# A change to a kernel

A Trainium2 kernel in raw Bass. Each change is traced through the code before it is run; then its result is given, and at the end why.

## The inputs

From the reference program:

~~~python
D_MODEL = 1024
BATCH = 1
SEQ = 256
DEPTH = 2
CHUNK = 64
QBLK = 128
A_HEADS = 4
A_DQK = 64
A_DV = 2 * A_DQK
B_HEADS = 4
B_DH = 128
C_HEADS = 4
C_DK = 128
C_DV = 256
ROPE_BASE = 10000.0
N_BRANCH = 3
D_FF = 2816
CONV_W = 3
LN_EPS = 1e-5
ALPHA = (2 * DEPTH) ** 0.25
BETA = (8 * DEPTH) ** -0.25
SPLITS = (A_HEADS * 2 * A_DQK, A_HEADS * 2 * A_DQK, A_HEADS * A_DV,
          B_HEADS * B_DH, B_HEADS * B_DH, B_HEADS * B_DH, B_HEADS,
          C_HEADS * C_DK, C_HEADS * C_DK, C_HEADS * C_DV, C_HEADS * C_DV,
          N_BRANCH * D_MODEL)
D_IN = int(sum(SPLITS))
SPLIT_IDX = tuple(int(v) for v in np.cumsum(SPLITS)[:-1])
N_MIXERS = 2
N_EVEN = (DEPTH + 1) // 2
N_ODD = DEPTH // 2
ALPHA_2 = (2.0 * DEPTH) ** 0.25
BETA_INIT = (8.0 * DEPTH) ** -0.25
GDN_K_HEADS = 4
GDN_V_HEADS = 8
GDN_HEAD_K = 128
GDN_HEAD_V = 128
GDN_KDIM = GDN_K_HEADS * GDN_HEAD_K
GDN_VDIM = GDN_V_HEADS * GDN_HEAD_V
GDN_CONV = 4
GDN_CHUNK = 64
GDN_QKV = 2 * GDN_KDIM + GDN_VDIM
def setup_inputs(seed=0):
    out = dict(first_inputs(seed))
    for name, value in second_inputs(seed + 1).items():
        if name != "x":
            out[name + "_2"] = value
    return out
def setup_inputs(seed=0):
    import zlib
    import numpy as np
    out = dict(_drawn_inputs(seed))
    spreads = {}
    factors = {'b_in': 4.112,
     'lam_q1': 43.81,
     'lam_k1': 5.207,
     'lam_q2': 8.0,
     'lam_k2': 5.32,
     'g_diff': 8.0,
     'g_ret': 8.0,
     'b_conv': 8.0,
     'a_norm_w_2': 18.332,
     'b_b_in_2': 5.057,
     'b_sinks_2': 8.0,
     'rel_bias_2': 3.052}
    for name, (base, spread) in spreads.items():
        noise = np.random.default_rng([zlib.crc32(name.encode()), seed]).standard_normal(out[name].shape)
        drawn = base * np.exp(spread * noise) if base else spread * noise
        out[name] = __import__('jax').numpy.asarray(drawn.astype(out[name].dtype))
    for name, factor in factors.items():
        out[name] = (out[name] * factor).astype(out[name].dtype)
    return out
~~~

## The kernel

This version passes the check below. Parts that the changes do not touch are left out, as marked.

~~~python
from contextlib import ExitStack
import math
import numpy as np
import concourse.bass as bass
from concourse import mybir
ALU = mybir.AluOpType
ACT = mybir.ActivationFunctionType
F32 = mybir.dt.float32
F32R = mybir.dt.float32r
AX = mybir.AxisListType.X
P = 128
S = 256
NT = S // P
D = 1024
KD = D // P
DEPTH = 2
# ... lines 17 to 27 left out
WQ_HEADS, WKV_HEADS, WD = 16, 2, 64
# ... lines 29 to 31 left out
NE = 8
FFE = 3584
NEG = -1.0e30
LAYERS = tuple(f"layer{l}" for l in range(DEPTH))
# ... lines 36 to 39 left out
def _halves(kind, n, halves=2):
# ... lines 41 to 43 left out
FRONT_SUMS = (2, 1, 3)
# ... lines 45 to 47 left out
        kind, c = ("A", n) if n < 3 else ("B", n - 3)
# ... lines 49 to 58 left out
NEXT = (2, 3, 0, 1)
W_LOADS = {
# ... lines 61 to 69 left out
ADA_LOADS = {part: [w for w in loads if w[0] == "next" or w[0] == "ada" and w[1] > 3] for part, loads in W_LOADS.items()}
# ... lines 71 to 75 left out
    rows = [("A", 0), ("adac", 0), ("lam", 0), ("ada", 4), ("A", 1), ("ada", 5), ("A", 2)]
    rows = rows if l else [("adac", 0)] + [r for r in rows if r[0] != "adac"]
# ... lines 78 to 90 left out
HALF = 2048
W_WIDTH = {"bf": 32, "ba": 128, "router": 64}
W_SLOTS, R_SLOTS, BANKS = 4, 4, 8
E_SLOTS, E_OVER, E_HIGHS = 9, 7, 6
# ... lines 95 to 183 left out
    half = C_DK // 2
# ... lines 185 to 206 left out
class Pass:
    def __init__(self, part, turn=None):
        self.part, self.turn = part, turn
    def value(self, per, k):
        for part, times in PASSES:
            if part == self.part:
                break
            assert times is not None or not per.get(part, 0)
            k += (times or 0) * per.get(part, 0)
        step = per.get(self.part, 0)
        return k if self.turn is None or step == 0 else self.turn * step + k
class Signal:
    def __init__(self, sem, name):
        self.sem, self.name, self.per, self.seen = sem, name, GIVEN.get(name, {}), {}
    def event(self, at):
        self.seen[at.part] = self.seen.get(at.part, 0) + 1
        return self.sem, 1
    def nth(self, at, k):
        return self.sem, at.value(self.per, k)
    def last(self, at):
        return self.nth(at, self.seen[at.part])
class Ring:
    def __init__(self, n, filled, freed, unit, order, count, start=None):
        self.n, self.filled, self.freed, self.unit = n, filled, freed, unit
        self.order, self.count, self.start = order, count, start or {}
# ... lines 232 to 235 left out
        slot = (i + self.start.get(at.part, 0)) % self.n
        return slot, i // self.n, self.users(slot)
    def slot(self, at, name):
        return self.place(at, name)[0]
    def vacant(self, at, name):
        slot, before, per = self.place(at, name)
        return self.freed[slot], at.value(per, before + 1)
    def fills(self, at, name):
        return self.filled[self.slot(at, name)], self.unit
    def full(self, at, name):
        slot, before, per = self.place(at, name)
        v = at.value(per, before + 1)
        return self.filled[slot], v * self.unit
    def part(self, at, name, k):
        sem, v = self.full(at, name)
        return sem, v - (self.unit - k) if k < self.unit else v
    def frees(self, at, name):
        return self.freed[self.slot(at, name)], 1
    def vacated(self, at, name):
        slot, before, per = self.place(at, name)
        return self.freed[slot], at.value(per, before + 2)
class Banks(Ring):
    def vacant(self, at, name):
        self.order[at.part].append(name)
        return super().vacant(at, name)
class Stream:
    def __init__(self, filled, freed, raised, lowered):
        self.filled, self.freed, self.raised, self.lowered = filled, freed, raised, lowered
    def slot(self, e, j):
        return (e * E_LOADS + j) % E_SLOTS if isinstance(e, int) else j % E_OVER
# ... lines 266 to 273 left out
    def vacant(self, e, j):
        return self.freed[self.slot(e, j)], self.turn(e, j, 1)
    def frees(self, e, j):
        return self.freed[self.slot(e, j)], 1
    def vacated(self, e, j):
        return self.freed[self.slot(e, j)], self.turn(e, j, 2)
    def fills(self, e, j):
        return self.filled[self.slot(e, j)], 16
    def full(self, e, j):
        return self.filled[self.slot(e, j)], self.turn(e, j, 1) * 16
# ... lines 284 to 287 left out
class Steps:
    def __init__(self):
        self.n, self.at = 0, None
    def count(self):
        self.n += 1
        return self.n
    def enter(self, part, turn=None):
        self.at, self.n = Pass(part, turn), 0
def program(nc, ins, out):
    ctx = ExitStack()
    with ctx:
        def sb(name, shape):
            return ctx.enter_context(nc.sbuf_tensor(name, shape, F32))
        def sem(name):
            return ctx.enter_context(nc.semaphore(name))
# ... lines 303 to 336 left out
        work = sb("work", [P, 1024])
# ... lines 338 to 344 left out
        spread = nc.dram_tensor("spread", (WQ_HEADS, P, 384), F32, kind="Internal").ap()
# ... lines 346 to 367 left out
        ada_acc = mod[:, 0:2, :]
# ... lines 369 to 381 left out
        ada_slots = view(18448, 2, HALF)
# ... lines 383 to 407 left out
        relrow = view(5632, 384)
        wbias = view(11776, WQ_HEADS, S)
# ... lines 410 to 445 left out
        csil = small[:, 226:234]
# ... lines 447 to 451 left out
        weights = Ring(W_SLOTS, [sem(f"weights_in{i}") for i in range(W_SLOTS)],
                       [sem(f"weights_freed{i}") for i in range(W_SLOTS)], 16, RING_LOADS,
                       {p: len(n) for p, n in RING_LOADS.items()}, RING_START)
        stream = Stream([sem(f"expert_in{i}") for i in range(E_SLOTS)],
                        [sem(f"expert_freed{i}") for i in range(E_SLOTS)],
                        sem("expert_raised"), sem("expert_lowered"))
# ... lines 458 to 485 left out
        def high_vacant(at, w):
            i = SPLIT[at.part].index(w)
            if i >= 2:
                return weights.vacated(at, SPLIT[at.part][i - 2])
            before = PASSES[[p for p, _ in PASSES].index(at.part) - 1][0]
            return weights.vacated(Pass(before), SPLIT[before][i - 2]) if SPLIT[before] else (weights.freed[i], 1)
        def raw(at, w):
            return W[:, weights.slot(at, w), :]
        def lows(at, w):
            return W_low[:, weights.slot(at, w), :]
        adas = Ring(2, [sem(f"ada_in{i}") for i in range(2)], [sem(f"ada_used{i}") for i in range(2)], 16,
                    ADA_LOADS, {p: len(n) for p, n in ADA_LOADS.items()})
        main_highs = Ring(2, [sem(f"high_ready{i}") for i in range(2)],
                          [sem(f"high_used{i}") for i in range(2)], 2, SPLIT,
                          {p: len(n) for p, n in SPLIT.items()})
        rows = Ring(R_SLOTS, [sem(f"rows_in{i}") for i in range(R_SLOTS)],
                    [sem(f"rows_freed{i}") for i in range(R_SLOTS)], 16, R_LOADS,
                    {p: len(n) for p, n in R_LOADS.items()})
        psum = Banks(BANKS, [sem(f"product_done{i}") for i in range(BANKS)],
                    [sem(f"bank_freed{i}") for i in range(BANKS)], 1, {p: [] for p, _ in PASSES}, JOBS)
# ... lines 506 to 511 stand in the diff
        ada_ready = sig("ada_ready")
        mod_ready = sig("mod_ready")
        c_silu = sig("c_silu")
        h_ready = sig("h_ready")
# ... lines 516 to 541 left out
        bias_made = sig("bias_made")
# ... lines 543 to 545 left out
        block = ctx.enter_context(nc.Block())
        @block.sync
        def _(sp):
            def load_weight(at, name, src):
                sp.wait_ge(*weights.vacant(at, name))
                n = W_WIDTH.get(name[0], HALF)
                sp.dma_start(raw(at, name)[:, 0:n], src[:, 0:n]).then_inc(*weights.fills(at, name))
# ... lines 553 to 583 left out
            def first_inputs():
                sp.dma_start(x[:, :, :], ins["x"].rearrange("(t p) d -> p t d", p=P)).then_inc(x_in, 16)
            def more_constants():
                sp.wait_ge(consts_in, 16)
                sp.dma_start(consts[:, 2 * P:], ins["constants"][:, 2 * P:]).then_inc(consts_in, 16)
            sp.dma_start(csil, ins["c_columns"]).then_inc(c_in, 16)
            sp.dma_start(consts[:, 0:2 * P], ins["constants"][:, 0:2 * P]).then_inc(consts_in, 16)
            for l in range(DEPTH):
                at = Pass(LAYERS[l])
                after = {("out", 0, 1): [("conv", 0)],
# ... lines 594 to 606 left out
            after = {("ba", 0, 0): [("lnc", 0), ("gconv", 0), ("gpar", 0)],
# ... lines 608 to 615 left out
            def load_expert(turn, j, e):
                sp.wait_ge(*stream.vacant(turn, j))
                sp.dma_start(expert_raw(turn, j), src[e, j]).then_inc(*stream.fills(turn, j))
            sp.wait_ge(*group_split.nth(at, 20))
            for e in range(NE):
                for j in range(E_LOADS):
                    if e == 0 and 3 <= j < 7:
                        sp.wait_ge(weights.freed[j - 3], Pass(EXPERTS[0]).value(weights.users(j - 3), 1))
# ... lines 624 to 627 left out
            sp.wait_ge(*plan_ready.nth(Pass(EXPERTS[0]), 1))
            n_over = sp.value_load(plan[0:1, 0:1], min_val=0, max_val=OVER)
            with sp.If(n_over):
                with sp.Fori(0, n_over) as i:
                    e = sp.value_load(plan[0:1, bass.ds(1 + i, 1)], min_val=0, max_val=NE - 1)
                    for j in range(E_LOADS):
                        load_expert(i, j, e)
            sp.wait_ge(stream.freed[8], stream.uses(8) + 1)
            at = Pass("end")
            for name in R_LOADS["end"]:
                load_row(at, name, row_source(at, name))
            for n in range(2):
                half = slice(n * 512, (n + 1) * 512)
# ... lines 641 to 667 stand in the diff
            at = None
            used = []
            def hand_back():
                while used:
                    w, job = used.pop()
                    pe.wait_ge(*psum.full(at, job))
                    pe.nop().then_inc(*weights.frees(at, w))
# ... lines 675 to 680 left out
            def chunk(name, w, src, kt, width, after=None, by_token=False):
                halves = (kt * width + HALF - 1) // HALF
                each = kt // halves
                for half in range(halves):
                    quarter = 2 * SPLIT[at.part].index(w + (half,)) + 1
# ... lines 686 to 688 left out
                    if half == 0:
                        acc = []
# ... lines 691 to 693 left out
                    for t in range(NT):
                        for k in range(each):
                            kk = half * each + k
                            if after is not None and k % 4 == 0:
                                group = t * 2 + kk // 4 if by_token else kk // 4 * NT + t
                                pe.wait_ge(*group_split.nth(at, after + group + 1))
# ... lines 700 to 709 left out
                    else:
                        last.then_inc(*weights.frees(at, w + (half,)))
# ... lines 712 to 716 left out
            def narrow(name, src, n, after=None):
                w, job = name + (0,), name + ("rows",)
                pe.wait_ge(*low_ready.nth(at, 2 * SPLIT[at.part].index(w) + 2))
# ... lines 720 to 722 left out
                for k in range(KD):
                    if after is not None and k % 4 == 0:
                        pe.wait_ge(*group_split.nth(at, after + 3 + k // 4))
# ... lines 726 to 738 left out
            def transposes(name, src, tiles, signal, first, waits_each=1, halves_each=0, by=None, quarters=None):
                hand_back()
                for q in quarters or range((tiles + 3) // 4):
                    for t in range(NT):
                        if signal is not None:
                            pe.wait_ge(*signal.nth(by or at, first + t * waits_each + q * halves_each))
# ... lines 745 to 786 left out
            def down(hid, tiles, between=lambda c: None):
                hand_back()
                jobs = [("down", t, n) for t in range(NT) for n in range(2)]
                acc = []
# ... lines 791 to 793 left out
                def row(k, j):
                    _, t, n = jobs[j]
# ... lines 796 to 819 left out
            def ada_first(c):
                pe.wait_ge(*psum.vacant(at, ("ada", c)))
                bank = banks[psum.slot(at, ("ada", c))]
                for half in range(2):
                    w = ("ada", c, half)
                    pe.wait_ge(*weights.full(at, w))
# ... lines 826 to 832 left out
                    if half == 0:
                        last.then_inc(*weights.frees(at, w))
# ... lines 835 to 837 left out
            def front_column(c):
                pe.wait_ge(*ada_ready.nth(at, FRONT_SUMS.index(c) + 1))
# ... lines 840 to 844 left out
            def ada_column(c):
                pe.wait_ge(*ada_ready.nth(at, c + 1 - ada_from))
                pe.wait_ge(*psum.vacant(at, ("ada", c)))
                bank = banks[psum.slot(at, ("ada", c))]
                for i in range(4):
                    a_ = c % 2 * 512 + i * P
                    last = mm(bank[:, i:i + 1], work[:, a_:a_ + P], ones[:, 0:1], start=True, stop=True)
                last.then_inc(*psum.fills(at, ("ada", c)))
            def ada_row(c):
                pe.wait_ge(*ada_ready.nth(at, c + 1 - ada_from))
# ... lines 855 to 858 left out
            def next_column(m):
                pe.wait_ge(*ada_ready.nth(at, 12 - ada_from + m + 1))
# ... lines 861 to 880 left out
            def attend_T(kind, h_, t, u, maps, src=None):
                hand_back()
                pe.wait_ge(*(probs if kind == "A" else exped).nth(at, u + 1))
# ... lines 884 to 902 left out
            pe.wait_ge(*c_silu.nth(Pass("start"), 1))
            for l in range(DEPTH):
                at = Pass(LAYERS[l])
                ada_from = 4 if l else 4 - len(FRONT_SUMS)
                if l:
                    norm_transposes("hT", 1, by=Pass(LAYERS[l - 1]))
                else:
# ... lines 910 to 912 left out
                    transposes("hT", x, KD, None, 0)
                    for c in FRONT_SUMS:
                        front_column(c)
# ... lines 916 to 924 stand in the diff
                narrow(("bf", 0), hTs, 4)
                def background():
                    for c in range(6):
                        yield from chunk(("C", c), ("C", c), hTs, KD, 512)
                    for c in range(6):
                        yield from chunk(("gate", c), ("gate", c), hTs, KD, 512)
                bg = background()
# ... lines 932 to 938 stand in the diff
                def scores_a(u):
                    h_, t = divmod(u, NT)
                    attend("A", h_, t, aT[:, h_, :], aT[:, 4 + h_, :], 2)
# ... lines 942 to 944 left out
                scores_a(0)
                for h_ in range(A_HEADS):
                    for t in range(NT):
# ... lines 948 to 956 stand in the diff
                            attend_out("A", ph, pt, u - 1, lambda m, kt: zA[:, kt, 1024 + ph * P:1024 + (ph + 1) * P], 1)
                        u += 1
                next(bg)
# ... lines 960 to 962 left out
                attend_out("A", 3, 1, u - 1, lambda m, kt: zA[:, kt, 1024 + 3 * P:1024 + 4 * P], 1)
# ... lines 964 to 1003 left out
                for _ in bg:
# ... lines 1005 to 1013 left out
                transposes("mT", mix, KD, h_ready, 1, 1, NT, quarters=(0,))
                run(c)
                transposes("mT", mix, KD, h_ready, 1, 1, NT, quarters=(1,))
                for n in range(2):
                    run(chunk(("out", n), ("out", n), mixTs, KD, 512, None if n else 12))
                norm_transposes("h2T", 0)
                def between_up(j):
                    if j == 12:
                        ada_row(10)
# ... lines 1023 to 1029 stand in the diff
            at = Pass("middle")
            norm_transposes("gxT", 1, by=Pass(LAYERS[-1]))
            narrow(("ba", 0), hTs, 16, 0)
            def qkv(i):
                quarter = 2 * SPLIT["middle"].index(("qkv", i, 0)) + 1
# ... lines 1035 to 1351 left out
            def expert(e, gather_next):
                done = []
                def hand_back_slot():
                    while done:
                        j, job = done.pop()
                        pe.wait_ge(*psum.full(at, job))
                        pe.nop().then_inc(*stream.frees(e, j))
# ... lines 1359 to 1366 left out
                for c in range(n):
                    pe.wait_ge(*psum.vacant(at, ("up", c)))
                    bank = banks[psum.slot(at, ("up", c))]
                    for half in range(2):
                        j = 2 * c + half
                        pe.wait_ge(*stream.is_lowered(e, j))
# ... lines 1373 to 1379 left out
                        if half == 0:
                            last.then_inc(*stream.frees(e, j))
# ... lines 1382 to 1395 left out
                acc = []
# ... lines 1397 to 1399 left out
                for k in range(FFE // P):
                    c, i = divmod(k, 2)
                    j = 2 * n + c
                    if i == 0:
                        pe.wait_ge(*stream.is_lowered(e, j))
# ... lines 1405 to 1415 left out
                    if i == 1 and k < FFE // P - 1:
                        last.then_inc(*stream.frees(e, j))
# ... lines 1418 to 1435 left out
            for e in range(NE - 1):
                at = Pass(EXPERTS[e])
                expert(e, True)
                chosen()
            at = Pass(EXPERTS[-1])
            expert(NE - 1, False)
            pe.wait_ge(*plan_ready.nth(Pass(EXPERTS[0]), 1))
            n_over = pe.value_load(plan[0:1, 0:1], min_val=0, max_val=OVER)
            with pe.If(n_over):
                with pe.Fori(0, n_over) as i:
                    at = Pass("over", i)
# ... lines 1447 to 1452 stand in the diff
            do = nc.scalar.activation
            def evacuate(jobs, dst, signal, scale=None):
                for job in jobs:
# ... lines 1456 to 1467 left out
            def raise_weight(at, w):
                if (at.part, w) not in EARLY:
                    act.wait_ge(*high_vacant(at, w))
                act.wait_ge(*weights.full(at, w))
                width = W_WIDTH.get(w[0], HALF)
                for cols in (slice(0, width // 2), slice(width // 2, width)):
                    do(high_slot(at, w)[:, cols], raw(at, w)[:, cols],
                       ACT.Copy).then_inc(main_highs.filled[main_highs.slot(at, w)], 1)
# ... lines 1476 to 1912 left out
            act.wait_ge(*plan_ready.nth(Pass(EXPERTS[0]), 1))
# ... lines 1914 to 1923 left out
        def _(dve):
            v = Steps()
            V = nc.vector
            tt, ts, stt = V.tensor_tensor, V.tensor_scalar, V.scalar_tensor_tensor
            def add_row(job, r, dst, width=512, plus=None):
                dve.wait_ge(*psum.full(v.at, job))
                bank = banks[psum.slot(v.at, job)]
                if plus is None:
                    tt(dst, bank[:, 0:width], r[:, 0:width], ALU.add).then_inc(*psum.frees(v.at, job))
                    dve.wait_ge(*psum.vacated(v.at, job))
                else:
                    stt(dst, bank[:, 0:width], plus, r[:, 0:width], ALU.add, ALU.add).then_inc(*psum.frees(v.at, job))
                    dve.wait_ge(*psum.vacated(v.at, job))
            def lower_weight(at, w):
                width = W_WIDTH.get(w[0], HALF)
                for n, cols in enumerate((slice(0, width // 2), slice(width // 2, width))):
                    dve.wait_ge(*main_highs.part(at, w, n + 1))
                    tt(lows(at, w)[:, cols], raw(at, w)[:, cols], high_slot(at, w)[:, cols].bitcast(F32),
                       ALU.subtract).then_inc(*low_ready.event(at))
            def low(n):
                for _ in range(n):
                    lower_weight(v.at, next(state["split"]))
# ... lines 1946 to 1948 left out
            def shifted(name, scale, shift, between=lambda q: None):
                for q in range(2):
# ... lines 1951 to 1957 left out
                    for t in range(NT):
# ... lines 1959 to 1961 left out
                        tt(hT_low[:, f, cols], hT[:, f, cols], hT_high[:, f, cols].bitcast(F32), ALU.subtract
                           ).then_inc(*group_split.event(v.at))
                    between(q)
            def lower_slot(e, j):
                dve.wait_ge(*stream.is_raised(e, j))
                tt(expert_low(e, j), expert_raw(e, j), expert_high(j).bitcast(F32), ALU.subtract
                   ).then_inc(stream.lowered, 1)
            def low_tiles(name, n, dst, first=0):
                for q in range(first, n):
                    for t in range(NT):
# ... lines 1972 to 1981 left out
                        dve.nop().then_inc(*group_split.event(v.at))
            def front_sum(c):
                acc = front_acc[c]
                for f in range(KD):
                    w = ("ada", c, f // 4)
                    if f % 4 == 0:
                        dve.wait_ge(*weights.full(v.at, w))
                    part = raw(v.at, w)[:, f % 4 * 512:(f % 4 + 1) * 512]
                    if f == 0:
                        i = ts(acc, part, csil[:, 0:1], None, ALU.mult)
                    else:
                        i = stt(acc, part, csil[:, f:f + 1], acc, ALU.mult, ALU.add)
                    i.then_inc(dve_done, 1)
                    dve.wait_ge(dve_done, v.count())
# ... lines 1996 to 2044 stand in the diff
                bank = banks[psum.slot(v.at, ("next", m))]
                d = modc[:, 4 * c:4 * c + 4]
                stt(d, bank[:, 0:4], 1.0 if c in (2, 3) else 0.0, d, ALU.add, ALU.add
                    ).then_inc(*psum.frees(v.at, ("next", m)))
                dve.wait_ge(*psum.vacated(v.at, ("next", m)))
            def fold(g, b, sh, sc, to):
# ... lines 2051 to 2054 left out
                tt(modc[:, to + 8:to + 16], modc[:, to + 8:to + 16], modc[:, sh:sh + 8], ALU.add).then_inc(dve_done, 1)
                dve.wait_ge(dve_done, v.count())
            def ada_in(c):
                if c in (4, 5, 10, 11):
                    dve.wait_ge(*rows.full(v.at, ("ada", c)))
                    r = R[:, rows.slot(v.at, ("ada", c)), :]
                    add_row(("ada", c), r, mod[:, (4, 5, 10, 11).index(c), :])
                    dve.nop().then_inc(*rows.frees(v.at, ("ada", c)))
                    return
                dve.wait_ge(*psum.full(v.at, ("ada", c)))
                bank = banks[psum.slot(v.at, ("ada", c))]
                n = (c if c < 4 else c - 2) * 4
                m = modc[:, n:n + 4]
                if c == 0:
                    tt(m, bank[:, 4:8], m, ALU.add).then_inc(dve_done, 1)
                    dve.wait_ge(dve_done, v.count())
                stt(m, bank[:, 0:4], 1.0 if c in (2, 3, 8, 9) else 0.0, m, ALU.add, ALU.add
                    ).then_inc(*psum.frees(v.at, ("ada", c)))
                dve.wait_ge(*psum.vacated(v.at, ("ada", c)))
# ... lines 2074 to 2088 left out
            def stat(t):
                V.bn_aggr(meanvar[:, t, :], stats[:, 2 * t:2 * t + 2, :]).then_inc(dve_done, 1)
                dve.wait_ge(dve_done, v.count())
                ts(inv[:, t:t + 1], meanvar[:, t, 1:2], EPS, None, ALU.add).then_inc(*var_ready.event(v.at))
# ... lines 2093 to 2110 left out
            def scale_x(at, name, n, signal=None):
# ... lines 2112 to 2116 left out
                tt(half, half, g.unsqueeze(1).to_broadcast([P, NT, 512]), ALU.mult).then_inc(*rows.frees(at, (name, f"g{n}")))
                dve.wait_ge(*rows.vacated(at, (name, f"g{n}")))
                tt(half, half, b.unsqueeze(1).to_broadcast([P, NT, 512]), ALU.add).then_inc(*rows.frees(at, (name, f"b{n}")))
# ... lines 2120 to 2122 left out
            def residual(jobs, gate, alpha, last=True):
                for job in jobs:
# ... lines 2125 to 2128 left out
                    if gate is None:
                        stt(dst, dst, alpha, bank[:, :], ALU.mult, ALU.add).then_inc(*psum.frees(v.at, job))
                        dve.wait_ge(*psum.vacated(v.at, job))
                    else:
                        tt(work[:, 0:512], bank[:, :], mod[:, gate + n, :], ALU.mult).then_inc(*psum.frees(v.at, job))
                        dve.wait_ge(*psum.vacated(v.at, job))
                        stt(dst, dst, alpha, work[:, 0:512], ALU.mult, ALU.add).then_inc(dve_done, 1)
# ... lines 2136 to 2186 left out
            def hidden_conv(n, hid, taps, between):
# ... lines 2188 to 2199 left out
                for j in range(n):
# ... lines 2201 to 2204 left out
                    stt(c[:, 1:S], u[:, 0:S - 1], taps[:, n + j:n + j + 1], c[:, 1:S], ALU.mult, ALU.add).then_inc(dve_done, 1)
                    dve.wait_ge(dve_done, v.count())
                    stt(c[:, 2:S], u[:, 0:S - 2], taps[:, j:j + 1], c[:, 2:S], ALU.mult, ALU.add).then_inc(*hid_pre.event(v.at))
# ... lines 2208 to 2216 left out
            def mask(kind, h_, t, u, maps, scale, bias):
                K = (t + 1) * P
                b = u % 2
                for m in range(maps):
# ... lines 2221 to 2223 left out
                    stt(scores[:, b, m, 0:K], bank[:, 0:K], scale, bias(m, K), ALU.mult, ALU.add).then_inc(*psum.frees(v.at, job))
# ... lines 2225 to 2233 left out
            for l in range(DEPTH):
# ... lines 2235 to 2273 left out
                def take_chunk(kind, c, dst, signal):
                    dve.wait_ge(*rows.full(v.at, (kind, c)))
                    r = R[:, rows.slot(v.at, (kind, c)), :]
                    for t in range(NT):
                        add_row((kind, c, t), r, dst(t))
# ... lines 2279 to 2298 stand in the diff
                                      ).then_inc(*rows.frees(v.at, ("adac", 0)))
                        dve.wait_ge(*rows.vacated(v.at, ("adac", 0)))
# ... lines 2301 to 2307 stand in the diff
                tt(logf[:, 0:8].rearrange("p (t h) -> p t h", t=NT),
                   banks[psum.slot(v.at, ("bf", 0))][:, 0:8].rearrange("p (t h) -> p t h", t=NT),
                   r[:, 0:4].unsqueeze(1).to_broadcast([P, NT, 4]), ALU.add).then_inc(*psum.frees(v.at, ("bf", 0)))
# ... lines 2311 to 2317 stand in the diff
                        r = R[:, rows.slot(v.at, (kind, c)), :]
                        for t in range(NT):
                            add_row((kind, c, t), r, dst(t))
                        dve.nop().then_inc(*rows.frees(v.at, (kind, c)))
# ... lines 2322 to 2325 left out
                    for c in range(6):
                        part = (zCqk, zCv, zCg)[c // 2]
                        one("C", c, lambda t: part[:, t, (c % 2) * 512:(c % 2 + 1) * 512])
                        yield
                    for c in range(6):
                        g = (gA, gB, gC)[c // 2]
                        one("gate", c, lambda t: g[:, t, (c % 2) * 512:(c % 2 + 1) * 512])
                        yield
# ... lines 2334 to 2350 left out
                def log_forget():
                    stt(t8, f8, -1.0, f8, ALU.mult, ALU.min).then_inc(dve_done, 1)
# ... lines 2353 to 2356 left out
                    ts(t8, t8, 1.0, None, ALU.add).then_inc(dve_done, 1)
# ... lines 2358 to 2361 left out
                    stt(f8, f8, 0.0, t8, ALU.min, ALU.subtract).then_inc(dve_done, 1)
# ... lines 2363 to 2365 left out
                def spread_forget():
                    for t in range(NT):
                        V.tensor_copy(forget[:, t, :, :], f3[:, t, :].unsqueeze(2).to_broadcast([P, B_HEADS, S])).then_inc(dve_done, 1)
# ... lines 2369 to 2380 left out
                def mask_a(u):
                    mask("A", u // NT, u % NT, u, 2, A_DQK ** -0.5, lambda m, K: blocks[:, 2 * P - K:2 * P])
# ... lines 2383 to 2385 left out
                for u in range(8):
# ... lines 2387 to 2394 left out
                    dve.wait_ge(dve_done, v.count())
                    ts(scores[:, b, 1, 0:K], scores[:, b, 1, 0:K], rsum[:, b, 1:2], None, ALU.mult).then_inc(dve_done, 1)
                    dve.wait_ge(dve_done, v.count())
# ... lines 2398 to 2411 stand in the diff
                    if u == 4:
                        fold(32, 40, 16, 24, 64)
                    if u == 5:
# ... lines 2415 to 2418 left out
                def sums_a():
                    for t in range(NT):
                        sq = work[:, 0:512]
# ... lines 2422 to 2425 left out
                        if t == NT - 1:
                            ts(invs, invs, 1.0 / P, EPS, ALU.mult, ALU.add).then_inc(*var_ready.event(v.at))
                            dve.wait_ge(*var_ready.last(v.at))
                def scale_a():
# ... lines 2430 to 2432 left out
                    for t in range(NT):
                        ya = yA[:, t, :].rearrange("p (h f) -> p h f", h=A_HEADS)
                        tt(ya, ya, invs[:, 4 * t:4 * t + 4].unsqueeze(2).to_broadcast([P, A_HEADS, P]), ALU.mult).then_inc(dve_done, 1)
                        dve.wait_ge(dve_done, v.count())
                        stt(yA[:, t, :], yA[:, t, :], lam[:, 3:4], g, ALU.mult, ALU.mult).then_inc(*y_ready.event(v.at))
                        dve.wait_ge(*y_ready.last(v.at))
                    dve.nop().then_inc(*rows.frees(v.at, ("gdiff", 0)))
                def rotate(t, s):
# ... lines 2441 to 2455 left out
                    tt(t2, w[0], w[2], ALU.add).then_inc(dve_done, 1)
# ... lines 2457 to 2511 left out
                ts(invs, meanvar[:, 0:8, 1], EPS, None, ALU.add).then_inc(*var_ready.event(v.at))
# ... lines 2513 to 2534 left out
                def gated(b_, n, signal=None):
                    g = (gA, gB, gC)[b_]
                    for t in range(NT):
# ... lines 2538 to 2544 left out
                        else:
                            tt(work[:, 0:512], bank[:, :], g[:, t, cols], ALU.mult).then_inc(*psum.frees(v.at, job))
# ... lines 2547 to 2565 left out
                gated(2, 0, h_ready)
# ... lines 2567 to 2569 left out
                gated(2, 1, h_ready)
# ... lines 2571 to 2577 left out
                def keep_taps(q):
                    if q == 0:
                        dve.wait_ge(*rows.full(v.at, ("conv", 0)))
                        V.tensor_copy(taps_kept[:, :], R[:, rows.slot(v.at, ("conv", 0)), 0:88]
                                      ).then_inc(*rows.frees(v.at, ("conv", 0)))
                        dve.wait_ge(*rows.vacated(v.at, ("conv", 0)))
# ... lines 2584 to 2611 stand in the diff
                    fold(48, 56, 0, 8, 80)
                low_next(LAYERS[l + 1] if l + 1 < DEPTH else "middle", 1)
                residual(DOWN, 2, ALPHA)
                second_norm()
# ... lines 2616 to 2619 left out
            v.enter("middle")
            state["std"], state["group"], state["split"] = 0, 0, iter(SPLIT["middle"][1:])
            shifted_rows("gxT", modc[:, 48:56], modc[:, 56:64], lambda q: low(q))
            for n in range(2):
                scale_x(Pass(LAYERS[-1]), "ln2", n)
# ... lines 2625 to 2642 left out
            stt(t16, decays, -1.0, decays, ALU.mult, ALU.min).then_inc(*g_gate.event(v.at))
# ... lines 2644 to 2653 left out
            def spread_decays(t):
                V.tensor_copy(gplus[t], spread8(d16[:, t, :]))
                ts(gminus[t], spread8(d16[:, t, :]), -1.0, None, ALU.mult).then_inc(*g_spread.event(v.at))
# ... lines 2657 to 2665 left out
            for n, p in enumerate(QKV):
# ... lines 2667 to 2682 left out
                if n == 1:
                    dve.wait_ge(*g_gated.nth(v.at, 1))
                    ts(t16, t16, 1.0, None, ALU.add).then_inc(*g_gate.event(v.at))
                    low(1)
                if n == 2:
                    dve.wait_ge(*g_gated.nth(v.at, 2))
                    stt(decays, decays, 0.0, t16, ALU.max, ALU.add).then_inc(dve_done, 1)
# ... lines 2690 to 2756 left out
            def first(t):
# ... lines 2758 to 3044 left out
            V.tensor_copy(work[:, 0:3 * NE], bank[:, 0:3 * NE]).then_inc(*psum.frees(v.at, ("count", 0)))
# ... lines 3046 to 3050 left out
            index = const("slots")
# ... lines 3052 to 3065 left out
            def list_over():
                more, number = work[:, 64:64 + NE], work[:, 72:72 + NE]
# ... lines 3068 to 3234 left out
    at = 0
# ... lines 3236 to 3247 left out
        ada = _columns(i["w_ada"][l])
# ... lines 3249 to 3329 left out
def kernel(**inputs):
# ... lines 3331 to 3334 left out
    ins = {n: nc.dram_tensor("in_" + n, a.shape, F32, kind="ExternalInput").ap() for n, a in arrays.items()}
# ... lines 3336 to 3339 left out
~~~

## The check

Each version is built for the chip and then run in the instruction-level simulator with its race detector on. The run must end, and the outputs must be finite and agree with the reference within bounds. A version can fail by a data race, a semaphore race, a deadlock, NaN or inf, wrong values, a read of memory that it has not written, or a refusal by the build. The simulator fills memory that was never written with NaN and refuses most reads of bytes that still belong to an earlier tile. The race detector takes semaphore waits and drains, with what follows from them, as order. Queue order serves between TensorE's matmuls and transposes, except in the row-tile case below; on another engine it does not order a compute instruction's write after an earlier compute instruction's read, whatever the distance. It also counts as data races, when nothing orders them, two engines on one PSUM bank and 32-partition quadrant, reads included; two matmuls from different row tiles of one tiling mode into one bank and quadrant; and two Pool instructions in which different Q7 cores both read or both write the same 16 partitions, the cores being counted from each operand's start partition. A wait on an engine's compute instruction covers its earlier compute instructions. Most reads of SBUF or PSUM bytes last written under another tensor's name are refused, padding included.

## Change 1, to the kernel above

~~~diff
--- before.py
+++ after.py
@@ -506,6 +506,7 @@
         consts_in, x_in, c_in = sem("consts_in"), sem("x_in"), sem("c_in")
         out_written, bias_out, bias_in = sem("out_written"), sem("bias_out"), sem("bias_in")
         pe_step, act_done, dve_done = sem("pe_step"), sem("act_done"), sem("dve_done")
+        pool_done = sem("pool_done")
         low_ready = sig("low_ready")
         group_high = sig("group_high")
         group_split = sig("group_split")
@@ -641,27 +642,6 @@
                 sp.wait_ge(*h_ready.nth(at, n + 1))
                 sp.dma_start(out.rearrange("(t p) d -> p t d", p=P)[:, :, half], x[:, :, half]).then_inc(out_written, 16)
             sp.wait_ge(out_written, 32)
-        @block.gpsimd
-        def _(pool):
-            for s in weights.freed + stream.freed + main_highs.freed + adas.freed + rows.freed + psum.freed:
-                pool.sem_inc(s, 1)
-            for p in LAYERS:
-                at = Pass(p)
-                for name in ADA_LOADS[p]:
-                    if name == ("ada", 4, 0) and p == LAYERS[0]:
-                        pool.wait_ge(*weights.full(at, ("A", 0, 0)))
-                    if name == ("ada", 10, 0):
-                        pool.wait_ge(*group_split.nth(at, 20))
-                    pool.wait_ge(*adas.vacant(at, name))
-                    n = W_LOADS[p].index(name)
-                    pool.dma_start(ada_slots[:, adas.slot(at, name), :], ins["w_" + p][n]).then_inc(*adas.fills(at, name))
-            at = Pass("middle")
-            pool.wait_ge(*bias_made.nth(at, 1))
-            pool.dma_start(spread, relrow[0:WQ_HEADS, :].unsqueeze(1).to_broadcast([WQ_HEADS, P, 384])
-                           ).then_inc(bias_out, 16)
-            pool.wait_ge(bias_out, 16)
-            shifted = bass.AP(spread.tensor, P - 1, [[383, P], [P * 384, WQ_HEADS], [1, S]])
-            pool.dma_start(wbias, shifted).then_inc(bias_in, 16)
         @block.tensor
         def _(pe):
             mm, turn_over = nc.tensor.matmul, nc.tensor.transpose
@@ -916,9 +896,9 @@
                 for n in range(6):
                     kind, c = ("A", n) if n < 3 else ("B", n - 3)
                     run(chunk((kind, c), (kind, c), hTs, KD, 512, 0 if n == 0 else None, l > 0))
-                    if n in (1, 3, 4, 5):
+                    if n > 1:
                         hand_back()
-                        {1: ada_row, 3: ada_row}.get(n, ada_column)({1: 4, 3: 5, 4: 6, 5: 7}[n])
+                        (ada_row if n < 4 else ada_column)(n + 2)
                     if n == 3:
                         pe.wait_ge(*zA_ready.nth(at, 6))
                         transposes("aT", zA, 8, None, 0)
@@ -932,7 +912,6 @@
                 next(bg)
                 hand_back()
                 narrow_turned(("bf", 0), 4)
-                ada_column(8)
                 pe.wait_ge(consts_in, 32)
                 pe.wait_ge(*qkT_ready.nth(at, 4))
                 u = 0
@@ -948,9 +927,9 @@
                         if u < 7:
                             scores_a(u + 1)
                         next(bg)
-                        if u == 4:
+                        if u in (0, 2):
                             hand_back()
-                            ada_column(9)
+                            ada_column(8 + u // 2)
                         attend_T("A", h_, t, u, 1)
                         if u:
                             ph, pt = divmod(u - 1, NT)
@@ -1023,7 +1002,7 @@
                     if j == 18:
                         ada_row(11)
                 def between_down(c):
-                    if l + 1 < DEPTH and c in (0, 3, 6, 8):
+                    if l + 1 < DEPTH and c in (1, 3, 6, 8):
                         next_column((c + 1) // 3)
                 up(FF1 // P, 16, between_up)
                 down(hid1, FF1 // P, between_down)
@@ -1447,6 +1426,69 @@
                     gather()
                     chosen()
                     expert(i, False)
+        @block.gpsimd
+        def _(pool):
+            pooled = Steps()
+            pool_ts, pool_tt = nc.gpsimd.tensor_scalar, nc.gpsimd.tensor_tensor
+            def load_ada(at, name):
+                pool.wait_ge(*adas.vacant(at, name))
+                n = W_LOADS[at.part].index(name)
+                pool.dma_start(ada_slots[:, adas.slot(at, name), :], ins["w_" + at.part][n]
+                               ).then_inc(*adas.fills(at, name))
+            def sum_chunk(at, chunk_, acc, more):
+                for half in range(2):
+                    w = chunk_ + (half,)
+                    pool.wait_ge(*adas.full(at, w))
+                    part = ada_slots[:, adas.slot(at, w), :].rearrange("p (k n) -> p k n", k=4)
+                    for k in range(4):
+                        f = 4 * half + k
+                        d = acc if f == 0 else part[:, k, :]
+                        pool_ts(d, part[:, k, :], csil[:, f:f + 1], None, ALU.mult).then_inc(pool_done, 1)
+                        pooled.count()
+                    pool.wait_ge(pool_done, pooled.n)
+                    for k in range(4):
+                        if 4 * half + k:
+                            pool_tt(acc, acc, part[:, k, :], ALU.add).then_inc(pool_done, 1)
+                            pool.wait_ge(pool_done, pooled.count())
+                    pool.nop().then_inc(*adas.frees(at, w))
+                    if half:
+                        pool.nop().then_inc(*ada_ready.event(at))
+                    after = ADA_LOADS[at.part].index(w) + 2
+                    if after < len(ADA_LOADS[at.part]) and ADA_LOADS[at.part][after][:2] not in (("ada", 10),):
+                        load_ada(at, ADA_LOADS[at.part][after])
+            for s in weights.freed + stream.freed + main_highs.freed + adas.freed + rows.freed + psum.freed:
+                pool.sem_inc(s, 1)
+            for p in LAYERS:
+                at = Pass(p)
+                pooled.enter(p)
+                if p == LAYERS[0]:
+                    pool.wait_ge(*weights.full(at, ("A", 0, 0)))
+                for name in ADA_LOADS[p][0:2]:
+                    load_ada(at, name)
+                if p == LAYERS[0]:
+                    pool.wait_ge(*ada_ready.nth(at, len(FRONT_SUMS)))
+                else:
+                    pool.wait_ge(*h_ready.nth(Pass(LAYERS[0]), 8))
+                for c in range(4, 10):
+                    acc = work[:, c % 2 * 512:c % 2 * 512 + 512]
+                    if c > 5 or p == LAYERS[0] and c == 5:
+                        pool.wait_ge(*psum.full(at, ("ada", c - 2)))
+                    sum_chunk(at, ("ada", c), acc, c < 9)
+                pool.wait_ge(*group_split.nth(at, 20))
+                chunks = [("ada", 10), ("ada", 11)] + [("next", c) for c in NEXT if p != LAYERS[-1]]
+                for name in ADA_LOADS[p][12:14]:
+                    load_ada(at, name)
+                for m, chunk_ in enumerate(chunks):
+                    if m > 1:
+                        pool.wait_ge(*psum.full(at, chunks[m - 2] if m < 4 else ("next", m - 4)))
+                    sum_chunk(at, chunk_, ada_acc[:, m % 2, :], m < len(chunks) - 1)
+            at = Pass("middle")
+            pool.wait_ge(*bias_made.nth(at, 1))
+            pool.dma_start(spread, relrow[0:WQ_HEADS, :].unsqueeze(1).to_broadcast([WQ_HEADS, P, 384])
+                           ).then_inc(bias_out, 16)
+            pool.wait_ge(bias_out, 16)
+            shifted = bass.AP(spread.tensor, P - 1, [[383, P], [P * 384, WQ_HEADS], [1, S]])
+            pool.dma_start(wbias, shifted).then_inc(bias_in, 16)
         @block.scalar
         def _(act):
             a = Steps()
@@ -1996,49 +2038,6 @@
                     if f % 4 == 3:
                         dve.nop().then_inc(*weights.frees(v.at, w))
                 dve.nop().then_inc(*ada_ready.event(v.at))
-            def first_steps():
-                for c in range(4, 10):
-                    acc = work[:, c % 2 * 512:c % 2 * 512 + 512]
-                    if c > 5:
-                        dve.wait_ge(*psum.full(v.at, ("ada", c - 2)))
-                    for f in range(KD):
-                        w = ("ada", c, f // 4)
-                        if f % 4 == 0:
-                            dve.wait_ge(*adas.full(v.at, w))
-                        part = ada_slots[:, adas.slot(v.at, w), f % 4 * 512:(f % 4 + 1) * 512]
-                        if f == 0:
-                            i = ts(acc, part, csil[:, 0:1], None, ALU.mult)
-                        else:
-                            i = stt(acc, part, csil[:, f:f + 1], acc, ALU.mult, ALU.add)
-                        i.then_inc(dve_done, 1)
-                        dve.wait_ge(dve_done, v.count())
-                        if f % 4 == 3:
-                            dve.nop().then_inc(*adas.frees(v.at, w))
-                        if f == KD - 1:
-                            dve.nop().then_inc(*ada_ready.event(v.at))
-                        yield
-            def ada_steps(l):
-                chunks = [("ada", 10), ("ada", 11)] + [("next", c) for c in NEXT if l + 1 < DEPTH]
-                for m, (kind, c) in enumerate(chunks):
-                    acc = ada_acc[:, m % 2, :]
-                    if m > 1:
-                        dve.wait_ge(*psum.full(v.at, chunks[m - 2] if m < 4 else ("next", m - 4)))
-                    for f in range(KD):
-                        w = (kind, c, f // 4)
-                        if f % 4 == 0:
-                            dve.wait_ge(*adas.full(v.at, w))
-                        part = ada_slots[:, adas.slot(v.at, w), f % 4 * 512:(f % 4 + 1) * 512]
-                        if f == 0:
-                            i = ts(acc, part, csil[:, 0:1], None, ALU.mult)
-                        else:
-                            i = stt(acc, part, csil[:, f:f + 1], acc, ALU.mult, ALU.add)
-                        i.then_inc(dve_done, 1)
-                        dve.wait_ge(dve_done, v.count())
-                        if f % 4 == 3:
-                            dve.nop().then_inc(*adas.frees(v.at, w))
-                        if f == KD - 1:
-                            dve.nop().then_inc(*ada_ready.event(v.at))
-                        yield
             def next_in(m):
                 c = NEXT[m]
                 dve.wait_ge(*psum.full(v.at, ("next", m)))
@@ -2279,20 +2278,13 @@
                         if signal is not None:
                             dve.nop().then_inc(*signal.event(v.at))
                     dve.nop().then_inc(*rows.frees(v.at, (kind, c)))
-                first = first_steps()
-                def sums(n):
-                    for _ in range(n):
-                        next(first, None)
                 for n in range(6):
                     kind, c = ("A", n) if n < 3 else ("B", n - 3)
                     z, ready = (zA, zA_ready) if n < 3 else (zB, zB_ready)
-                    low(1)
-                    sums(3)
-                    low(1)
+                    low(2)
                     take_chunk(kind, c, lambda t: z[:, t, c * 512:(c + 1) * 512], ready)
-                    if n in (1, 3, 4, 5):
-                        ada_in({1: 4, 3: 5, 4: 6, 5: 7}[n])
-                    sums(3 if n else 5)
+                    if n > 1:
+                        ada_in(n + 2)
                     if l and n == 0:
                         dve.wait_ge(*rows.full(v.at, ("adac", 0)))
                         V.tensor_copy(modc[:, 16:64], R[:, rows.slot(v.at, ("adac", 0)), 16:64]
@@ -2301,7 +2293,6 @@
                     if n == 0:
                         lam_row()
                 low(1)
-                sums(2)
                 dve.wait_ge(*rows.full(v.at, ("bf", 0)))
                 r = R[:, rows.slot(v.at, ("bf", 0)), :]
                 dve.wait_ge(*psum.full(v.at, ("bf", 0)))
@@ -2311,7 +2302,6 @@
                 dve.wait_ge(*psum.vacated(v.at, ("bf", 0)))
                 dve.nop().then_inc(*rows.frees(v.at, ("bf", 0)))
                 low(1)
-                ada_in(8)
                 def background():
                     def one(kind, c, dst):
                         dve.wait_ge(*rows.full(v.at, (kind, c)))
@@ -2398,14 +2388,12 @@
                     stt(scores[:, b, 0, 0:K], scores[:, b, 0, 0:K], rsum[:, b, 0:1],
                                       scores[:, b, 1, 0:K], ALU.mult, ALU.add).then_inc(*probs.event(v.at))
                     dve.wait_ge(*probs.last(v.at))
-                    if u == 4:
-                        ada_in(9)
+                    if u in (1, 3):
+                        ada_in(8 + u // 2)
                     if u % 2 == 0:
                         next(bg)
                     if u:
                         a_out(u - 1)
-                    if u < 4:
-                        sums(2)
                     low(1)
                     if u in (2, 3, 4):
                         next(forgets)
@@ -2584,28 +2572,23 @@
                         dve.nop().then_inc(*taps_ready.event(v.at))
                     low(q)
                 shifted_rows("h2T", modc[:, 64:72], modc[:, 72:80], keep_taps)
-                steps_ = ada_steps(l)
                 def between_up(j):
                     if j < 2:
                         scale_x(v.at, "ln1", j)
                         return
-                    for _ in range(2 if j > 13 and j % 2 else 1):
-                        next(steps_, None)
-                    if j == 17:
+                    if j == 14:
                         ada_in(10)
                     if j == 20:
                         ada_in(11)
                 hidden_conv(FF1 // P, hid1, taps_kept, between_up)
                 for c in range(FF1 // 256 - 2):
                     low(1)
-                    for _ in range(3):
-                        next(steps_, None)
                     if c == 0 and l + 1 < DEPTH:
                         dve.wait_ge(*rows.full(v.at, ("nextc", 0)))
                         V.tensor_copy(modc[:, 0:16], R[:, rows.slot(v.at, ("nextc", 0)), 0:16]
                                       ).then_inc(*rows.frees(v.at, ("nextc", 0)))
                         dve.wait_ge(*rows.vacated(v.at, ("nextc", 0)))
-                    if l + 1 < DEPTH and c in (1, 5, 8):
+                    if l + 1 < DEPTH and c in (2, 5, 8):
                         next_in(c // 3)
                 if l + 1 < DEPTH:
                     next_in(3)
~~~

### Trace

1. Hunks in order.
 - Adds semaphore `pool_done`.
 - Removes the old gpsimd block, which only loaded `ada_slots` and did the bias DMAs.
 - PE: ada jobs 4..7 move to n = 2..5, jobs 8 and 9 to u = 0 and 2, and `next_column(0)` to c = 1.
 - Adds a Pool block after the tensor block: loads, sums into `work` and `ada_acc`, increments of `ada_ready`.
 - DVE: drops `first_steps` and `ada_steps`. `ada_in` moves to n > 1, to u = 1 and 3, and to j = 14. `next_in(0)` moves to c = 2.

2. Block order. `Banks.vacant` appends each job to `order` while the PE block is traced, and Pool now calls `psum.full`. The new Pool block stands after the tensor block, so the names exist. The job set is unchanged, so the `JOBS` counts hold.

3. `sum_chunk`, first half, c = 4. Four `pool_ts` run: f = 0 writes `acc`, and f = 1..3 write `part` in place. `pool.wait_ge(pool_done, pooled.n)` waits for 4. Three `pool_tt` follow, each with its own wait (5, 6, 7). The second half has 4 + 4, reaching 15. The nops that free the slot and raise `ada_ready` come after the last wait, so a sequencer-only nop signals finished work. All operands are SBUF fp32 with a [P,1] scalar. Nothing touches PSUM, and each Q7 core stays on its own 16 partitions.

4. Does `pooled.n` restart wrongly? `enter(p)` resets it to 0 and sets no Pool wait base, while `wait_ge(pool_done, pooled.n)` is a raw value. If `n` restarts at 0 in layer 1, waits of 4, 5, 6 would already be met by layer 0's total of 12 × 15 = 180. The DVE uses the same idiom: `v.enter("middle")`, then raw `dve.wait_ge(dve_done, v.count())`.

5. How is that resolved? `Steps.enter` prints `self.at, self.n = Pass(part, turn), 0`, and `count` returns plain `self.n`. For `dve_done` a reset with no clear would make later waits vacuous. The DVE block is not printed whole, so a clear or base for `dve_done` may sit in hidden lines such as 2225 to 2233. For `pool_done` every line is printed: the Pool block has no clear, and `sem("pool_done")` is a plain semaphore.

6. Layer 0 by hand: chunks 4..9, 10, 11 and four next chunks make 12 chunks of 15 increments, so `pool_done` ends at 180. Layer 1: `pooled.enter("layer1")` sets n = 0. Chunk 4, first half: four `pool_ts`, n = 4, and `wait_ge(pool_done, 4)` passes at once at 180. Then `pool_tt(acc, acc, part[:, 1, :])` is issued with nothing ordering it after the `pool_ts` that wrote `acc` and `part`. Its own wait is for 5, also already met. Layer 1 has 8 chunks, so n ends at 120, below 180, and no layer 1 wait on `pool_done` ever holds anything.

7. Is the missing order harmless because each core takes its instructions in order? The Trainium skill's GPSIMD reference says consecutive Pool instructions are no barrier between Q7 cores. Here each core rereads only its own partitions, which may give right values on the same core. The check, however, takes waits and drains as order, and queue order serves only between TensorE instructions. It states outright that queue order does not order a write after an earlier read.

8. The frees are worse. `pool.nop().then_inc(*adas.frees(at, w))` is sequencer-only. With vacuous waits it can fire while `pool_tt` still reads `part`. `load_ada` then waits on `adas.vacant`, which that nop has met, and the DMA overwrites `ada_slots`. The nop on `ada_ready` likewise lets PE's `ada_row(4)` read `work` before the adds land. These are cross-engine races. Only a hidden clear of `pool_done` by another engine could save them, and nothing printed gives one: the name is new in this diff and is used only in this block.

9. Could PASSES or a hidden hook reset it? `Signal` and `Ring` values add across passes through `at.value`, so their semaphores are never cleared. `dve_done` with raw `v.count()` would then have the same trouble in the passing version, unless hidden lines clear it between passes. Existing lines cannot name `pool_done`, but a generic clear or an engine-side rebase inside `wait_ge` cannot be excluded, since lines 303 to 336 are not printed.

10. Remaining places: `ada_ready` order. In layer 0 Pool waits for the third DVE event before its own increments, so two incrementing engines are ordered. That wait also covers `csil`.

11. Load indices. After ("ada", 9, 0), index 10, the next is 12, which is skipped as ("ada", 10). Entries 12:14 load after `group_split` 20, the old guard. At m = 4 Pool waits for ("next", 0), which PE produces at c = 1.

12. Reuse of `work` by the DVE after u = 3 follows `ada_in(8)` and `ada_in(9)`, which wait for `psum.full`. Column 9 lands at u = 3, before `fold` at u = 4.

13. Rows ring. ("ada", 4) is entry 3, slot 3, and entry 7 needs it freed, now at n = 2. The DVE's `low(2)` at n = 2 comes earlier and needs the next chunk's weights. Whether SP loads that row before those weights is in lines left out, so a deadlock is only possible.

14. Weighing. The printed Pool code gives layer 1 waits that 180 earlier increments already meet, with a DMA refill and PE reads behind them. That is a data race on every schedule unless a hidden mechanism rebases the step semaphores. The DVE's identical idiom in passing code is strong evidence that one exists, perhaps per engine and perhaps not covering a new name. The row-slot deadlock stands second. The forecast is a data race in layer 1's Pool sums, held with moderate confidence.

Verdict before the run: it fails with a data race (chance of passing: 42 in 100).

### Result

The version failed with a data race.

~~~text
RaceCondition: Single-core race (core 0)
READ(work) without proper synchronization with prior op WRITE(work) which is Pool instruction #212, but this READ is only synchronized with Pool instructions through #209.
Prior Instruction I-19244 :  PL TensorScalarPtr wait:S[ada_in0]>=208 out=[dt.float32@work_set:[[1024, 128], [1, 512]]] in=[dt.float32@arena_set+18448:[[22544, 128], [1, 512]], dt.float32@small_set+226:[[256, 128], [1, 1]]] op0=AluOpType.mult reverse0=False op1=AluOpType.bypass reverse1=False apply_transpose=False is_tensor_scalar_addr=False is_scalar_tensor_tensor=False is_tensor_tensor_scan=False negate_second_output=False  update:S[pool_done]++1
Current Instruction I-19249 :  PL TensorTensor wait:S[pool_done]>=4 out=[dt.float32@work_set:[[1024, 128], [1, 512]]] in=[dt.float32@work_set:[[1024, 128], [1, 512]], dt.float32@arena_set+18960:[[22544, 128], [1, 512]]] op=AluOpType.add  update:S[pool_done]++1
~~~

## Trying a fix

Step 6 found it. The prior write's `ada_in0` wait for 208 is the thirteenth fill of 16, so layer 1's first; the add's `pool_done` wait for 4 was already met by layer 0's 180. The count must continue across layers.

~~~diff
--- before.py
+++ after.py
@@ -1461,5 +1461,4 @@
             for p in LAYERS:
                 at = Pass(p)
-                pooled.enter(p)
                 if p == LAYERS[0]:
                     pool.wait_ge(*weights.full(at, ("A", 0, 0)))
~~~

`Steps` starts `n` at 0, and without `pooled.enter(p)` layer 1 counts from 181 to 300, so each wait covers its own sums and the frees and `ada_ready` nops behind them. `sum_chunk` takes `at` as an argument, so `pooled.at` is not needed. The failing run reached layer 1, which speaks against a row deadlock in layer 0. The remaining risk is a second race over `work` or `ada_acc` later in layer 1, hidden so far by this one. Chance of passing: 85 in 100.

The patched version passed the check.

The run bears out that letting the count run on is enough: with 181 to 300 in layer 1 the check passes, and neither the feared second race nor a row deadlock appears; the patched version was not run on a chip. The patch cures the fault. It gives up no part of the change, since `pooled.at` is read nowhere. That the count must continue, as the try put it, is too strict: a restart at 0 would also serve if `pool_done` were cleared between the layers, after the last wait on it and before the next increment (not run). The printed Pool block has no second reset of this kind.

## Why change 1 failed

The check supplies the deciding rule: waits and drains make order, and Pool queue order does not. That a wait covers a write only if its count cannot be reached before that write is done follows from `wait_ge` and the code. Before the change the sums ran on the DVE in `first_steps` and `ada_steps`, with a `dve_done` wait after each step.

On a chip, the Trainium skill's GPSIMD reference places the hazard between different cores, while here each core rereads its own 16 partitions. Its PSUM page bears on the `pool.nop()` increments: a nop is no completion signal. With empty waits, `ada_ready` could reach TensorE before the sums land. Harm is therefore possible (not run).

The trace in hindsight. The forecast was right, and by the real cause; steps 4 and 6 decided it. Step 1 is wrong on two points, neither of which bears on the verdict. The removed gpsimd block did not only load `ada_slots` and do the bias DMAs: it also raised the freed semaphores with `pool.sem_inc(s, 1)`, which the new block keeps. Of PE's ada jobs 4..7 only job 4 moves, from n = 1 to n = 2; jobs 5, 6 and 7 already stood at n = 3, 4 and 5. Steps 5, 9 and 14 leaned on left-out lines for a possible clear or rebase; the result shows that none protects `pool_done`. How `dve_done` stays sound across `v.enter` remains in left-out lines. Step 13's possible row-slot deadlock did not occur in the patched version, which keeps the same row order and job placement. Step 8's follow-on races were not reported by the failing run, which stopped at an earlier pair; in the patched version the cumulative waits stand before those nops.

To carry over. When a change adds a step counter and semaphore to an engine, check that every reset of the counter is matched by a clear of the semaphore; otherwise recount the first wait after the reset against the total already reached, and look at the nop increments that rely on it.
